# A change to a kernel

A Trainium2 kernel in raw Bass. Each change is traced through the code before it is run; then its result is given, and at the end why.

## The inputs

From the reference program:

~~~python
D_MODEL = 1024
BATCH = 1
SEQ = 512
DEPTH = 1
GRID_W = 64
CTX_LEN = 256
N_HEADS = 8
QK_NOPE_DIM = 64
QK_ROPE_DIM = 32
V_HEAD_DIM = 64
Q_LORA_RANK = 384
KV_LORA_RANK = 256
ROPE_THETA = 10000.0
CONV_DIM = 512
CONV_WIDTH = 3
D_FF = 2816
Q_BLOCK = 128
EPS = 1e-6
ATTN_DIM = N_HEADS * V_HEAD_DIM
KV_END = KV_LORA_RANK
KR_END = KV_END + QK_ROPE_DIM
Q_END = KR_END + Q_LORA_RANK
CX_END = Q_END + CONV_DIM
CB_END = CX_END + CONV_DIM
CC_END = CB_END + CONV_DIM
GA_END = CC_END + D_MODEL
GC_END = GA_END + D_MODEL
IN_COLS = GC_END
kernel_name = 'hybrid_mla_shortconv_convffn_dit_block'
_drawn_inputs = setup_inputs
def setup_inputs(seed: int = 0) -> dict:
    key = jax.random.key(seed)
    ks = jax.random.split(key, 24)
    L, D = DEPTH, D_MODEL
    def nrm(k, shape, fan_in, gain=1.0):
        return jax.random.normal(k, shape, jnp.float32) * (gain * fan_in ** -0.5)
    def norm_gain(k, shape):
        return 1.0 + 0.05 * jax.random.normal(k, shape, jnp.float32)
    def bias(k, shape):
        return 0.02 * jax.random.normal(k, shape, jnp.float32)
    return {
        'x': jax.random.normal(ks[0], (BATCH, SEQ, D), jnp.float32),
        'c': jax.random.normal(ks[1], (BATCH, D), jnp.float32),
        'ctx': jax.random.normal(ks[2], (BATCH, CTX_LEN, D), jnp.float32),
        'c_ctx': jax.random.normal(ks[3], (D,), jnp.float32),
        'w_ada': nrm(ks[4], (L, D, 6 * D), D, 0.5),
        'b_ada': bias(ks[5], (L, 6 * D)),
        'norm1_g': norm_gain(ks[6], (L, D)),
        'w_in': nrm(ks[7], (L, D, IN_COLS), D),
        'q_norm_g': norm_gain(ks[8], (L, Q_LORA_RANK)),
        'kv_norm_g': norm_gain(ks[9], (L, KV_LORA_RANK)),
        'w_uq': nrm(ks[10], (L, Q_LORA_RANK, N_HEADS * (QK_NOPE_DIM + QK_ROPE_DIM)), Q_LORA_RANK),
        'w_ukv': nrm(ks[11], (L, KV_LORA_RANK, N_HEADS * (QK_NOPE_DIM + V_HEAD_DIM)), KV_LORA_RANK),
        'conv_w': nrm(ks[12], (L, CONV_WIDTH, CONV_DIM), CONV_WIDTH),
        'conv_b': bias(ks[13], (L, CONV_DIM)),
        'w_attn_out': nrm(ks[14], (L, ATTN_DIM, D), ATTN_DIM),
        'w_conv_out': nrm(ks[15], (L, CONV_DIM, D), CONV_DIM),
        'w_o': nrm(ks[16], (L, D, D), D),
        'norm2_g': norm_gain(ks[17], (L, D)),
        'w_up': nrm(ks[18], (L, D, 2 * D_FF), D),
        'ffn_conv_w': nrm(ks[19], (L, CONV_WIDTH, 2 * D_FF), CONV_WIDTH),
        'ffn_conv_b': bias(ks[20], (L, 2 * D_FF)),
        'w_down': nrm(ks[21], (L, D_FF, D), D_FF),
        'final_g': norm_gain(ks[22], (D,)),
    }
def setup_inputs(seed=0):
    import zlib
    import numpy as np
    out = dict(_drawn_inputs(seed))
    spreads = {}
    factors = {'ctx': 8.0,
     'c_ctx': 4.159,
     'norm1_g': 3.045,
     'q_norm_g': 8.0,
     'kv_norm_g': 8.0,
     'w_uq': 4.16,
     'conv_b': 26.147,
     'norm2_g': 3.579,
     'ffn_conv_b': 8.0}
    for name, (base, spread) in spreads.items():
        noise = np.random.default_rng([zlib.crc32(name.encode()), seed]).standard_normal(out[name].shape)
        drawn = base * np.exp(spread * noise) if base else spread * noise
        out[name] = __import__('jax').numpy.asarray(drawn.astype(out[name].dtype))
    for name, factor in factors.items():
        out[name] = (out[name] * factor).astype(out[name].dtype)
    return out
~~~

## The kernel

This version passes the check below. Parts that the changes do not touch are left out, as marked.

~~~python
from contextlib import ExitStack
import numpy as np
import concourse.bass as bass
from concourse import mybir
F32 = mybir.dt.float32
F32R = mybir.dt.float32r
ACT = mybir.ActivationFunctionType
ALU = mybir.AluOpType
AX = mybir.AxisListType
P = 128
D = 1024
T = 512
# ... lines 13 to 18 left out
QR, KVR = 384, 256
CONV = 512
FF = 2816
# ... lines 22 to 29 left out
GA_END = CC_END + D
DT = D // P
QT, KVT, CT, FT = QR // P, KVR // P, CONV // P, FF // P
# ... lines 33 to 35 left out
SLOTS = 4
# ... lines 37 to 39 left out
R_C, R_CC, R_BADA, R_N1, R_N2, R_FG = 0, 8, 16, 64, 72, 80
R_QG = 88
R_KVG = R_QG + QT
R_CB = R_KVG + KVT
R_CW = R_CB + CT
R_END0 = R_CW + 3 * CT
R_FW = P
R_FB = R_FW + 6 * FT
R_END = R_FB + 2 * FT
U_ADA = 0
CTX_SUM_AT = R_END + 16
U_KR = U_ADA + 2 * DT - 4
U_UQ = (U_KR + 2, U_KR + 3, U_KR + 5, U_KR + 6)
U_CX0, U_CC0 = U_KR + 4, U_KR + 7
U_V = U_KR + 8
U_N = U_V + 1
U_CONV = U_N + 1
U_MERGE = U_CONV + 3 * CT - 2
U_O = U_MERGE + 3 * DT
U_UP = U_O + DT
U_DOWN = U_UP + 2 * FT
U_ALL = U_DOWN + FT
H2_ORDER = (0, 4, 1, 5, 2, 6, 3, 7)
CHUNK = 2 * P
CHUNKS = D // CHUNK
LATENT_BANK = (0, 1, 2, 4, 6)
LOWER_BANK, UPPER_BANK = (4, 6, 0, 4, 5, 5), (5, 1, 7, 5, 7, 7)
CONV_TURNS = ((0, 2, 0, 12), (0, 2, 12, 12)) + tuple(
    (j, n, at, size) for j in range(1, CT) for n, size in ((0, 8), (1, 8), (2, 6)) for at in range(0, 3 * DT, size))
# ... lines 69 to 74 stand in the diff
def build(nc, x, c, ctx, c_ctx, w_ada, b_ada, norm1_g, w_in, q_norm_g, kv_norm_g, w_uq, w_ukv, conv_w,
          conv_b, w_attn_out, w_conv_out, w_o, norm2_g, w_up, ffn_conv_w, ffn_conv_b, w_down, final_g,
          rope_tab, out):
    stack = ExitStack()
    with stack:
        def sem(name):
            return stack.enter_context(nc.semaphore(name))
        def sb(name, shape, dt=F32, scope=stack):
            return scope.enter_context(nc.sbuf_tensor(name, shape, dt))
        raw = sb("raw", [P, RAW, UNIT])
        whi = sb("whi", [P, SLOTS, UNIT], F32R)
        wlo = sb("wlo", [P, SLOTS, UNIT], F32R)
        hhi = sb("hhi", [P, DT, T], F32R)
        hlo = sb("hlo", [P, DT, T], F32R)
        work = sb("work", [P, 6, T])
        tab = sb("tab", [P, T])
        ident = sb("ident", [P, P])
        ones = sb("ones", [P, P])
        eps = sb("eps", [P, 1])
        prm = sb("prm", [P, R_END])
        mod = sb("mod", [P, 6 * DT])
        shift = sb("shift", [P, 2, DT])
        gain0 = sb("gain0", [P, DT])
        gain = sb("gain", [P, 3, DT])
        cvec = sb("cvec", [P, DT, 2])
        sel = sb("sel", [4, 2])
        small = sb("small", [P, 32])
        early = ExitStack()
        xt = sb("xt", [P, TT, D], scope=early)
# ... lines 104 to 117 left out
        sb("gap5", [P, TT * D + 2 * DT * KVR + SLOTS * UNIT], scope=first)
# ... lines 119 to 147 left out
        sb("gap4", [P, 2 * CT * T], scope=mrg)
        mhi = sb("mhi", [P, DT, T], F32R, scope=mrg)
        mlo = sb("mlo", [P, DT, T], F32R, scope=mrg)
        ada2 = sb("ada2", [P, 3, D], scope=mrg)
        sb("gap2", [P, 512], scope=mrg)
        adacc = sb("adacc", [P, 4 * D], scope=mrg)
        gbc = sb("gbc", [P, 2, D], scope=mrg)
        mrg.close()
        out_w = ExitStack()
        ohi = sb("ohi", [P, DT - SLOTS, D], F32R, scope=out_w)
        olo = sb("olo", [P, DT - SLOTS, D], F32R, scope=out_w)
# ... lines 159 to 162 left out
        x2 = sb("x2", [P, TT, D], scope=res)
        fgbc = sb("fgbc", [P, D], scope=res)
# ... lines 165 to 170 left out
        yo = sb("yo", [P, TT, D], scope=fin)
        fin.close()
        ps = stack.enter_context(nc.psum_tensor("ps", [P, 8, BANK], F32))
# ... lines 174 to 190 left out
        S = {}
        def s(name):
            if name not in S:
                S[name] = sem(name)
            return S[name]
# ... lines 196 to 220 left out
        def merge_tile(slot, d):
            view = raw[:, slot % RAW, :].rearrange("p (k n) -> p k n", n=P)
            return [(view[:, 0:CT, :], rows_of(w_attn_out, 0, CT, d * P, P)),
                    (view[:, CT:2 * CT, :], rows_of(w_conv_out, 0, CT, d * P, P))]
# ... lines 225 to 243 left out
        def views(u, slot):
# ... lines 245 to 252 left out
            if isinstance(u, int) and U_O + SLOTS <= u < U_UP:
                return plain(raw, slot % RAW), plain(ohi, slot), plain(olo, slot)
            return plain(raw, slot % RAW), plain(whi, slot), plain(wlo, slot)
        def split_hi(act, u, slot, free=None):
            arrived(act, u, slot)
            wait(act, w_used, u - SLOTS + 1 if free is None else free)
            rv, hv, _ = views(u, slot)
            for n, (r, h) in enumerate(zip(rv, hv)):
                ins = nc.scalar.activation(h, r, ACT.Copy)
            ins.then_inc(w_hi, 1)
        def split_lo(e, u, slot, engine=None):
# ... lines 264 to 321 left out
        def xn2(t):
            return flat[:, t % 3 * D:(t % 3 + 1) * D]
# ... lines 324 to 331 left out
        def _(sp):
# ... lines 333 to 335 left out
            small_loads = [
                (0, R_N2 - 16, norm2_g.rearrange("(r n) -> r n", n=P), DT),
# ... lines 338 to 340 left out
                (0, R_CB - 16, conv_b.rearrange("(r n) -> r n", n=P), CT),
                (0, R_CW - 16, conv_w.rearrange("k (r n) -> (k r) n", n=P), 3 * CT),
# ... lines 343 to 350 left out
            def ada_load(u):
# ... lines 352 to 360 left out
                for i in range(2):
                    r = (u % 4 * 2 + i) * P
                    src = w_ada[r:r + P, 0:2 * D].rearrange("p (g n) -> p g n", g=2)[:, :, at:at + CHUNK]
# ... lines 364 to 403 left out
                                  ukv[:, k, :, NOPE:]) for k in range(KVT)])
            slot = U_N % SLOTS
            load(sp, U_N, slot, [(raw[:, slot % RAW, k * 512:(k + 1) * 512].rearrange("p (h n) -> p h n", n=NOPE),
                                  ukv[:, k, :, 0:NOPE]) for k in range(KVT)])
            def load_ada2(n):
                k, g = n // 4, n % 4
                wait(sp, s("ada2_used"), n - 2)
                sp.dma_start(ada2[:, n % 3, :], w_ada[k * P:(k + 1) * P, (2 + g) * D:(3 + g) * D]).then_inc(s(f"ada2_loaded{n % 3}"), 16)
            conv_load(0, 2)
            for j in range(1, CT):
                for n in range(3):
                    conv_load(j, n)
            def gate_load(d, n):
                m = 3 * d + n
                load(sp, U_MERGE + m, m % SLOTS, merge_tile(m % SLOTS, d) if n == 2 else
                     column_tile(m % SLOTS, w_in, (CC_END, GA_END)[n] + d * P))
            for n in range(3):
                gate_load(0, n)
            sp.wait_ge(s("pv_ps"), 2 * HEADS)
            for n, at in enumerate((2 * D, 5 * D)):
                sp.dma_start(gbc[:, n, :], b_ada[at:at + D].partition_broadcast(P)).then_inc(s("gbc_loaded"), 16)
            for d in range(DT):
                for m in range(max(3, ADA_ADDS[d])):
                    if m < ADA_ADDS[d]:
                        load_ada2(sum(ADA_ADDS[:d]) + m)
                    if m < 3 and d + 1 < DT:
# ... lines 430 to 436 stand in the diff
                load(sp, U_O + k, k % SLOTS, row_tile(k % SLOTS, w_o, k))
            with sp.Fori(0, FT // 2) as i:
                for n in range(4):
                    load(sp, U_UP + 4 * i + n, n, column_tile(n, w_up, (n % 2) * FF + (2 * i + n // 2) * P))
            with sp.Fori(0, FT // 4) as i:
                for n in range(4):
                    load(sp, U_DOWN + 4 * i + n, n, row_tile(n, w_down, 4 * i + n))
            for k in range(FT // 4 * 4, FT):
                load(sp, U_DOWN + k, k % 4, row_tile(k % 4, w_down, k))
            for t in range(TT - 1):
                sp.wait_ge(s("y_gain"), t + 1)
                sp.dma_start(out[t * P:(t + 1) * P, :], yo[:, t, :]).then_inc(s("stored"), 16)
            for n, ready in ((1, "y_dve"), (0, "y_act")):
                sp.wait_ge(s(ready), 1)
                sp.dma_start(out[(TT - 1) * P:TT * P, n * 512:(n + 1) * 512],
                             yo[:, TT - 1, n * 512:(n + 1) * 512]).then_inc(s("stored"), 16)
            sp.wait_ge(s("stored"), 16 * (TT + 1))
        @block.gpsimd
        def _(pool):
            nc.gpsimd.memset(ident[:], 0.0).then_inc(s("consts"), 1)
            nc.gpsimd.memset(ones[:], 1.0).then_inc(s("consts"), 1)
            nc.gpsimd.memset(eps[:], EPS).then_inc(s("consts"), 1)
            pool.wait_ge(s("consts"), 3)
            nc.gpsimd.affine_select(out=ident[:], in_=ident[:], compare_op=ALU.not_equal, fill=1.0, base=0,
                                    pattern=[[-1, P]], channel_multiplier=1).then_inc(s("consts"), 1)
            nc.gpsimd.memset(chl[:].bitcast(F32), 0.0).then_inc(s("chl_zero"), 1)
# ... lines 463 to 467 left out
            def first_context_add(k):
                pool.wait_ge(s("ctx_part"), k + 1)
                wait(pool, s("first_ctx"), k - 1)
                nc.gpsimd.tensor_tensor(out=first_ctx, in0=context_part(0) if k == 1 else first_ctx, in1=context_part(k),
                                        op=ALU.add).then_inc(s("first_ctx"), 1)
# ... lines 473 to 491 left out
            def keys_split(h):
# ... lines 493 to 495 left out
                if h > 0:
                    nc.gpsimd.tensor_scalar(khi[0:NOPE, h % 2, :], src, 1.0, None, ALU.mult).then_inc(s("k_hi"), 1)
# ... lines 498 to 540 left out
            conv_lo(CT - 1)
            split_lo(pool, U_MERGE + 3, 3)
            with pool.Fori(1, (U_O - U_MERGE) // 4 + 1) as i:
                for n in range(4):
                    split_lo(pool, U_MERGE + 4 * i + n, n)
            for k in range(SLOTS, DT):
                split_lo(pool, U_O + k, k - SLOTS)
            with pool.Fori(0, (U_DOWN - U_UP) // 4) as i:
                for n in range(4):
                    split_lo(pool, U_UP + 4 * i + n, n)
# ... lines 551 to 556 left out
            for t in range(TT - 1):
                pool.wait_ge(s("y_scaled"), t + 1)
                nc.gpsimd.tensor_tensor(out=yo[:, t, :], in0=yo[:, t, :], in1=fgbc[:], op=ALU.mult).then_inc(s("y_gain"), 1)
            pool.wait_ge(s("x3_sum"), 2 * TT - 1)
            nc.gpsimd.tensor_tensor(out=yo[:, TT - 1, 0:512], in0=x2[:, TT - 1, 0:512], in1=fgbc[:, 0:512],
                                    op=ALU.mult).then_inc(s("y_part0"), 1)
        @block.scalar
        def _(act):
# ... lines 565 to 581 left out
            def token_rms(t):
                act.wait_ge(s(f"x_loaded{t % TT}"), 16 * (t // TT + 1))
                wait(act, s("x_ssq"), t)
                nc.scalar.activation(flat[:, T:T + D], xt[:, t % TT, :], ACT.Square,
                                     accum_out=small[:, t:t + 1]).then_inc(s("x_ssq"), 1)
                act.wait_ge(s("x_ssq"), t + 1)
                nc.scalar.activation(small[:, 8 + t:9 + t], small[:, t:t + 1], ACT.Sqrt, bias=eps[:, 0:1],
                                     scale=1.0 / D).then_inc(s("x_rms"), 1)
# ... lines 590 to 592 left out
            def ada_hi(u):
                split_hi(act, u, u % SLOTS)
# ... lines 595 to 604 left out
            def stream_hi(n):
# ... lines 606 to 610 left out
                nc.scalar.activation(to[:, k, :], xnT[:, k, lo:hi], ACT.Identity, bias=shift[:, g, k:k + 1],
                                     scale=gain[:, g, k:k + 1]).then_inc(s("h_hi"), 1)
# ... lines 613 to 646 left out
            for u in (U_KR, U_KR + 1):
                split_hi(act, u, u % SLOTS)
# ... lines 649 to 659 left out
            for m in range(QT):
                act.wait_ge(s("lat_ps"), m + 1)
                nc.scalar.activation(work[:, 3 + m, :], ps[:, m, :], ACT.Square).then_inc(s("p_sq"), 1)
                nc.scalar.activation(cqhi[:, m, :], ps[:, m, :], ACT.Copy, scale=prm[:, R_QG + m:R_QG + m + 1]).then_inc(s("cq_hi"), 1)
# ... lines 664 to 666 left out
            for u in U_UQ[0:2]:
                split_hi(act, u, u % SLOTS)
# ... lines 669 to 673 left out
            split_hi(act, U_CX0, U_CX0 % SLOTS)
            def latent_rms():
# ... lines 676 to 679 left out
                split_hi(act, U_UQ[2], U_UQ[2] % SLOTS)
# ... lines 681 to 684 left out
            def conv_mid(j):
                act.wait_ge(s("c_prod"), j + 1)
                wait(act, s("z_lo"), j)
                nc.scalar.activation(conv_y, conv_x(j), ACT.Identity, bias=prm[:, R_CB + j:R_CB + j + 1],
                                     scale=prm[:, R_CW + CT + j:R_CW + CT + j + 1]).then_inc(s("c_mid"), 1)
# ... lines 690 to 693 left out
            for h in range(HEADS):
# ... lines 695 to 704 left out
                if h in (1, 3, 4, 5):
                    u = {1: U_UQ[3], 3: U_CC0, 4: U_V, 5: U_N}[h]
                    split_hi(act, u, u % SLOTS)
# ... lines 708 to 710 left out
            for n in range(2):
                split_hi(act, U_CONV + n, (U_CONV + n) % SLOTS)
# ... lines 713 to 745 left out
            for g in range(HEADS * TT):
# ... lines 747 to 762 left out
                if g in SPLIT_AT:
                    split_hi(act, U_CONV + SPLIT_AT[g], (U_CONV + SPLIT_AT[g]) % SLOTS)
                if g in X_AT:
                    conv_x_copy(X_AT[g])
                if g in MID_AT:
                    conv_mid(MID_AT[g])
                if g in Z_AT:
                    conv_hi(Z_AT[g])
            output_part(HEADS - 1)
            output_hi(HEADS - 1)
            conv_hi(CT - 1)
            split_hi(act, U_MERGE + 3, 3)
            for d in range(DT):
                b, w = 4 * (d % 2), 3 * (d % 2)
                for n in range(3):
                    m = 3 * d + n
                    if n < 2:
                        used(act, U_MERGE + m)
                        if d == 0:
                            act.wait_ge(s("z_lo"), CT)
                            act.wait_ge(s("o_lo"), HEADS)
                        wait(act, s("m_lo"), d - 1)
                        nc.scalar.activation(work[:, w + n, :], ps[:, b + n, :], ACT.Sigmoid).then_inc(s("g_sig"), 1)
                    else:
                        act.wait_ge(s("m_sum"), d + 1)
                        nc.scalar.activation(mhi[:, d, :], work[:, w + 2, :], ACT.Copy).then_inc(s("m_hi"), 1)
                    split_hi(act, U_MERGE + m + 4, m % SLOTS)
# ... lines 790 to 796 stand in the diff
                if t == 0:
                    act.wait_ge(s("m_lo"), DT)
                wait(act, s("x2T_ps"), t - 2)
                nc.scalar.activation(xn2(t), x2[:, t, :], ACT.Square, accum_out=small[:, t:t + 1]).then_inc(s("x2_sq"), 1)
                act.wait_ge(s("x2_sq"), t + 1)
                nc.scalar.activation(small[:, 4 + t:5 + t], small[:, t:t + 1], ACT.Sqrt, bias=eps[:, 0:1],
                                     scale=1.0 / D).then_inc(s("x2_rms"), 1)
            def normed2(t):
                act.wait_ge(s("x2_rinv"), t + 1)
                nc.scalar.activation(xn2(t), x2[:, t, :], ACT.Copy, scale=small[:, 8 + t:9 + t]).then_inc(s("x2_xn"), 1)
            def h2_hi(n, i):
                k = H2_ORDER[i]
                lo, hi = HALVES[n]
                act.wait_ge(s("h2_vd" if k < 4 else "h2_va"), DT // 2 * n + i // 2 + 1)
                nc.scalar.activation(hhi[:, k, lo:hi], h2v[:, k, :], ACT.Copy).then_inc(s("h2_hi"), 1)
            def h2_values(n, i):
                k = H2_ORDER[i]
                if i == 1:
                    act.wait_ge(s("x2T_ps"), 2 * n + 2)
                    wait(act, s("h2_lo"), DT * n)
                nc.scalar.activation(h2_v(k), h2_in(k), ACT.Identity, bias=mod[:, 3 * DT + k:3 * DT + k + 1],
                                     scale=gain[:, 2, k:k + 1]).then_inc(s("h2_va"), 1)
# ... lines 819 to 824 stand in the diff
                        rms2(t)
                        normed2(t)
                for i in range(0, DT, 2):
                    h2_values(n, i + 1)
                    h2_hi(n, i)
                    h2_hi(n, i + 1)
            def up(i, first):
                for jj in range(2):
                    j = 2 * i + jj
                    for n in range(2):
                        used(act, U_UP + 2 * j + n)
                        if first and jj == 0:
                            act.wait_ge(s("h2_lo"), 2 * DT)
                        if not (first and jj < 2):
                            act.wait_ge(s("f_prod"), j - 1)
                        nc.scalar.activation(work[:, 3 * jj + n, :], ps[:, (4 if first else 0) + 2 * jj + n, :], ACT.Identity,
                                             bias=col(prm, R_FB + n * FT + j),
                                             scale=col(prm, R_FW + 2 * FT + n * FT + j)).then_inc(s("up_mid"), 1)
                        split_hi(act, U_UP + 4 * i + 2 * jj + n + 4, 2 * jj + n)
                    act.wait_ge(s("up_gate"), 2 * j + 2)
                    nc.scalar.activation(work[:, 3 * jj, :], work[:, 3 * jj, :], ACT.Silu).then_inc(s("up_silu"), 1)
                    act.wait_ge(s("f_prod"), j + 1)
                    nc.scalar.activation(at1(fhi, j), work[:, 3 * jj + 2, :], ACT.Copy).then_inc(s("f_hi"), 1)
            up(0, True)
            with act.Fori(1, FT // 2) as i:
                up(i, False)
            with act.Fori(0, (FT - 4) // 4) as i:
                for n in range(4):
                    split_hi(act, U_DOWN + 4 + 4 * i + n, n)
            for k in range(4 + (FT - 4) // 4 * 4, FT):
                split_hi(act, U_DOWN + k, k % 4)
            nc.scalar.activation(small[:, 31:32], eps[:, 0:1], ACT.Sqrt).then_inc(s("table"), 1)
            for t in range(TT - 1):
# ... lines 858 to 862 left out
                nc.scalar.activation(small[:, 4 + t:5 + t], small[:, t:t + 1], ACT.Sqrt, bias=eps[:, 0:1],
                                     scale=1.0 / D).then_inc(s("x3_rms"), 1)
# ... lines 865 to 870 left out
            nc.scalar.activation(small[:, 13:14], small[:, 12:13], ACT.Identity, bias=eps[:, 0:1], scale=1.0 / D).then_inc(s("x3_base"), 1)
            act.wait_ge(s("x3_sum"), 2 * t + 2)
            nc.scalar.activation(junk[:, 512:D], x2[:, t, 512:D], ACT.Square, accum_out=small[:, t:t + 1]).then_inc(s("x3_sq"), 1)
            act.wait_ge(s("x3_base"), 1)
            act.wait_ge(s("x3_sq"), TT + 1)
            nc.scalar.activation(small[:, 4 + t:5 + t], small[:, t:t + 1], ACT.Sqrt, bias=small[:, 13:14],
                                 scale=1.0 / D).then_inc(s("x3_rms"), 1)
# ... lines 878 to 881 left out
        def _(dve):
            dve.wait_ge(s("chl_hi"), 1)
            nc.vector.tensor_tensor(out=chl[:, :, 2:4], in0=cvec[:], in1=chl[:, :, 0:2].bitcast(F32), op=ALU.subtract).then_inc(s("chl_lo"), 1)
            nc.vector.tensor_tensor(out=sel[:], in0=ident[0:4, 0:2], in1=ident[0:4, 2:4], op=ALU.add).then_inc(s("sel"), 1)
            def first_token(k):
                dve.wait_ge(ada_loaded[k // 2], 32)
                if k == 0:
                    nc.vector.tensor_scalar(ps[:, 3, :], first_part(k), cvec[:, k, 0:1], None, ALU.mult).then_inc(s("first_x"), 1)
                else:
                    dve.wait_ge(s("first_x"), k)
                    nc.vector.scalar_tensor_tensor(out=first_x if k == DT - 1 else ps[:, 3, :], in0=first_part(k),
                                                   scalar=cvec[:, k, 0:1], in1=ps[:, 3, :], op0=ALU.mult, op1=ALU.add).then_inc(s("first_x"), 1)
# ... lines 894 to 896 left out
            def token_scale(t, m, bank, done):
# ... lines 898 to 900 left out
                nc.vector.tensor_tensor(out=xnT[:, m:m + 4, t * P:(t + 1) * P], in0=ps[:, bank, :].rearrange("p (k n) -> p k n", n=P),
                                        in1=rows, op=ALU.mult).then_inc(s(done), 1)
# ... lines 903 to 906 left out
            def first_mods(j):
                dve.wait_ge(s("cols1_ps"), j + 1)
                nc.vector.tensor_scalar(shift[:, 0:1, j], ps[:, 3, j:j + 1], prm[:, R_BADA + j:R_BADA + j + 1], None,
                                        ALU.add).then_inc(s("mods1"), 1)
                nc.vector.tensor_scalar(gain[:, 0:1, j], ps[:, 3, 2 + j:3 + j], prm[:, R_N1 + j:R_N1 + j + 1],
                                        gain0[:, j:j + 1], ALU.mult, ALU.add).then_inc(s("mods1"), 1)
            def first_mods_context():
                dve.wait_ge(s("prm_ps"), 2)
                for j in range(2):
                    at = CTX_SUM_AT + j
                    nc.vector.tensor_scalar(shift[:, 1:2, j], ps[:, 7, at:at + 1], prm[:, R_BADA + j:R_BADA + j + 1], None,
                                            ALU.add).then_inc(s("mods1_ctx"), 1)
                    nc.vector.tensor_scalar(gain[:, 1:2, j], ps[:, 7, at + 2:at + 3], prm[:, R_N1 + j:R_N1 + j + 1],
                                            gain0[:, j:j + 1], ALU.mult, ALU.add).then_inc(s("mods1_ctx"), 1)
# ... lines 921 to 924 left out
            def token_norm(t):
# ... lines 926 to 928 left out
                nc.vector.tensor_scalar(xt[:, t % TT, :], xt[:, t % TT, :], small[:, 24 + t:25 + t], None, ALU.mult).then_inc(s("x_norm"), 1)
            def ada_lo(u):
                split_lo(dve, u, u % SLOTS, nc.vector)
            def mods1(c_):
                dve.wait_ge(s("cols1_ps"), c_ + 2)
                for j in range(2):
                    k = 2 * c_ + j
                    nc.vector.tensor_scalar(shift[:, :, k], ps[:, 3, 2 * j:2 * j + 2], prm[:, R_BADA + k:R_BADA + k + 1], None,
                                            ALU.add).then_inc(s("mods1"), 1)
                    nc.vector.tensor_scalar(gain[:, 0:2, k], ps[:, 3, 4 + 2 * j:6 + 2 * j], prm[:, R_N1 + k:R_N1 + k + 1],
                                            gain0[:, k:k + 1], ALU.mult, ALU.add).then_inc(s("mods1"), 1)
            def stream_value(n):
# ... lines 941 to 945 left out
                nc.vector.tensor_scalar(ht[:, n % 2, 0:hi - lo], xnT[:, k, lo:hi], gain[:, g, k:k + 1],
                                        shift[:, g, k:k + 1], ALU.mult, ALU.add).then_inc(s("h_t"), 1)
# ... lines 948 to 956 left out
            nc.vector.tensor_copy(prm[:, R_BADA:R_N2], ps[:, 7, 0:R_N2 - R_BADA]).then_inc(s("prm"), 1)
            dve.wait_ge(s("prm"), 1)
            nc.vector.scalar_tensor_tensor(out=gain0[:], in0=prm[:, R_BADA + DT:R_BADA + 2 * DT], scalar=1.0, in1=prm[:, R_N1:R_N1 + DT],
                                           op0=ALU.add, op1=ALU.mult).then_inc(s("gain0"), 1)
# ... lines 961 to 983 left out
            for c_ in range(1, CHUNKS):
                for u in range(4 * c_ - 4, 4 * c_):
                    ada_lo(u)
                if c_ == 2:
                    dve.wait_ge(s("prm_ps"), 2)
                    nc.vector.tensor_copy(prm[:, R_N2:R_END0], ps[:, 7, R_N2 - R_BADA:R_END0 - R_BADA]).then_inc(s("prm"), 1)
                    nc.vector.tensor_copy(prm[:, R_FW:R_END], ps[:, 7, R_FW:R_END]).then_inc(s("prm"), 1)
# ... lines 991 to 1002 left out
            for m in range(QT):
                dve.wait_ge(s("cq_hi"), m + 1)
                nc.vector.scalar_tensor_tensor(out=cqlo[:, m, :], in0=ps[:, m, :], scalar=prm[:, R_QG + m:R_QG + m + 1],
                                               in1=cqhi[:, m, :].bitcast(F32), op0=ALU.mult, op1=ALU.subtract).then_inc(s("cq_lo"), 1)
                if m >= 1:
                    dve.wait_ge(s("p_sq"), m + 1)
                    wait(dve, s("q_sum"), m - 1)
                    nc.vector.tensor_tensor(out=work[:, 3, :], in0=work[:, 3, :], in1=work[:, 3 + m, :], op=ALU.add).then_inc(s("q_sum"), 1)
# ... lines 1011 to 1014 left out
            nc.vector.tensor_tensor(out=kr_ps[NOPE:QK, :], in0=kr_ps[NOPE:QK, :], in1=tab[NOPE:QK, :], op=ALU.mult).then_inc(s("kr"), 1)
            dve.wait_ge(s("p_sq"), QT + 2)
            nc.vector.tensor_tensor(out=sqk[0], in0=sqk[0], in1=sqk[1], op=ALU.add).then_inc(s("k_ssq"), 1)
            used(dve, U_KR + 1)
            nc.vector.tensor_tensor(out=tmp, in0=kr_ps[QK:P, :], in1=tab[QK:P, :], op=ALU.mult).then_inc(s("kr"), 1)
            nc.vector.tensor_copy(kr[:, T:K], kr_ctx[NOPE:QK, :]).then_inc(s("kr"), 1)
            dve.wait_ge(s("kr"), 3)
            nc.vector.tensor_tensor(out=kr[:, 0:T], in0=kr_ps[NOPE:QK, :], in1=tmp, op=ALU.add).then_inc(s("kr"), 1)
# ... lines 1023 to 1036 left out
            for h in range(HEADS):
# ... lines 1038 to 1040 left out
                for n, (r, at) in enumerate(((r1, NOPE), (r2, QK))):
                    nc.vector.tensor_tensor(out=r, in0=ps[at:at + ROPE, QUERY_BANK[h % 3], :], in1=tab[at:at + ROPE, :],
                                            op=ALU.mult).then_inc(s("q_rope"), 1)
# ... lines 1044 to 1047 left out
                nc.vector.tensor_tensor(out=qval(h)[NOPE:QK, :], in0=r1, in1=r2, op=ALU.add).then_inc(s("q_rope"), 1)
                if h == 1:
# ... lines 1050 to 1054 left out
                    nc.vector.tensor_scalar(q_scale, q_scale, SCALE, None, ALU.mult).then_inc(s("q_rinv"), 1)
                if h in (1, 2):
                    rotary_key_split(h - 1)
                if 3 <= h < 3 + KVT:
                    m = h - 3
                    dve.wait_ge(s("k_spread"), 1)
                    nc.vector.scalar_tensor_tensor(out=ckraw[:, m, :], in0=ckraw[:, m, :], scalar=prm[:, R_KVG + m:R_KVG + m + 1],
                                                   in1=wide(4), op0=ALU.mult, op1=ALU.mult).then_inc(s("ck_t"), 1)
# ... lines 1063 to 1067 left out
            def conv_product(j):
                used(dve, conv_unit(j, 1))
                dve.wait_ge(s("c_x"), j + 1)
                nc.vector.tensor_tensor(out=conv_x(j), in0=ps[:, 7, :], in1=conv_x(j), op=ALU.mult).then_inc(s("c_prod"), 1)
            def conv_taps(j):
                dve.wait_ge(s("c_mid"), j + 1)
                nc.vector.scalar_tensor_tensor(out=conv_y[:, 1:T], in0=conv_x(j)[:, 0:T - 1], scalar=prm[:, R_CW + j:R_CW + j + 1],
                                               in1=conv_y[:, 1:T], op0=ALU.mult, op1=ALU.add).then_inc(s("c_tap"), 1)
                dve.wait_ge(s("c_tap"), 2 * j + 1)
                nc.vector.scalar_tensor_tensor(out=conv_y[:, 0:T - 1], in0=conv_x(j)[:, 1:T],
                                               scalar=prm[:, R_CW + 2 * CT + j:R_CW + 2 * CT + j + 1],
                                               in1=conv_y[:, 0:T - 1], op0=ALU.mult, op1=ALU.add).then_inc(s("c_tap"), 1)
            def conv_gate(j):
                dve.wait_ge(s("c_tap"), 2 * j + 2)
                used(dve, conv_unit(j, 2))
                nc.vector.tensor_tensor(out=conv_y, in0=ps[:, 7, :], in1=conv_y, op=ALU.mult).then_inc(s("c_z"), 1)
# ... lines 1084 to 1086 left out
            def maxima(g):
# ... lines 1088 to 1092 left out
                nc.vector.tensor_tensor(out=neg_bias(g), in0=top, in1=q_scale[:, g % TT:g % TT + 1], op=ALU.mult).then_inc(s("nbias"), 1)
            def normalize(g):
# ... lines 1095 to 1097 left out
                nc.vector.tensor_scalar(probs(g), probs(g), inv_sum(g), None, ALU.mult).then_inc(s("p_norm"), 1)
            def output_value(h):
                r = slice((h % 2) * VDIM, (h % 2 + 1) * VDIM)
                dve.wait_ge(s("o_part"), h + 1)
                nc.vector.tensor_tensor(out=work[r, 0, :], in0=ps[0:VDIM, 6, :], in1=work[r, 0, :], op=ALU.add).then_inc(s("o_val"), 1)
# ... lines 1103 to 1116 left out
                nc.vector.tensor_tensor(out=ptlo[:, 4:KT, t * P:(t + 1) * P],
                                        in0=ps[:, 5, 0:K - 4 * P].rearrange("p (k n) -> p k n", n=P),
                                        in1=pthi[:, 4:KT, t * P:(t + 1) * P].bitcast(F32), op=ALU.subtract).then_inc(s("pt_lo"), 1)
                if t == 0 and h % 2 == 0:
                    keys_lo(h + 1)
                if t == 1 and h >= 1:
                    output_value(h - 1)
                if g in PRODUCT_AT:
                    conv_product(PRODUCT_AT[g])
                if g in TAPS_AT:
                    conv_taps(TAPS_AT[g])
                if g in GATE_AT:
                    conv_gate(GATE_AT[g])
            output_value(HEADS - 1)
            def ada2_add(n):
                k, gg = n // 4, n % 4 * D
                dve.wait_ge(s(f"ada2_loaded{n % 3}"), 16 * (n // 3 + 1))
                if k == 0:
                    nc.vector.tensor_scalar(adacc[:, gg:gg + D], ada2[:, n % 3, :], cvec[:, k, 0:1], None, ALU.mult).then_inc(s("ada2_used"), 1)
                else:
                    dve.wait_ge(s("ada2_used"), n - 3)
                    nc.vector.scalar_tensor_tensor(out=adacc[:, gg:gg + D], in0=ada2[:, n % 3, :], scalar=cvec[:, k, 0:1],
                                                   in1=adacc[:, gg:gg + D], op0=ALU.mult, op1=ALU.add).then_inc(s("ada2_used"), 1)
            def gate_rows():
                dve.wait_ge(s("gbc_loaded"), 32)
                for n in range(4):
# ... lines 1143 to 1154 stand in the diff
                    nc.vector.tensor_tensor(out=work[:, w + n, :], in0=ps[:, b + 2 + n, :], in1=work[:, w + n, :],
                                            op=ALU.mult).then_inc(s("m_prod"), 1)
                dve.wait_ge(s("m_prod"), 2 * d + 2)
                wait(dve, s("m_lo"), d - 1)
                nc.vector.tensor_tensor(out=work[:, w + 2, :], in0=work[:, w, :], in1=work[:, w + 1, :],
                                        op=ALU.add).then_inc(s("m_sum"), 1)
# ... lines 1161 to 1172 stand in the diff
                    dve.wait_ge(s("gbc_sum"), 4)
                    dve.wait_ge(s("x2_loaded"), 16 * TT)
                dve.wait_ge(s("o_ps"), 2 * t + n + 1)
                nc.vector.tensor_tensor(out=ps[:, 2 * t + n, :], in0=ps[:, 2 * t + n, :], in1=gbc[:, 0, h], op=ALU.mult).then_inc(s("x2_mul"), 1)
                dve.wait_ge(s("x2_mul"), 2 * t + n + 1)
                nc.vector.tensor_tensor(out=x2[:, t, h], in0=ps[:, 2 * t + n, :], in1=x2[:, t, h], op=ALU.add).then_inc(s("x2_sum"), 1)
            def inverse_rms2(t):
                dve.wait_ge(s("x2_rms"), t + 1)
                nc.vector.reciprocal(small[:, 8 + t:9 + t], small[:, 4 + t:5 + t]).then_inc(s("x2_rinv"), 1)
            def h2_values(n, i):
                k = H2_ORDER[i]
                if i == 0:
                    dve.wait_ge(s("mods2"), 2)
                    dve.wait_ge(s("x2T_ps"), 2 * n + 2)
                    wait(dve, s("h2_lo"), DT * n)
                nc.vector.tensor_scalar(h2_v(k), h2_in(k), gain[:, 2, k:k + 1], mod[:, 3 * DT + k:3 * DT + k + 1],
                                        ALU.mult, ALU.add).then_inc(s("h2_vd"), 1)
            def h2_lo(n, i):
                k = H2_ORDER[i]
                lo, hi = HALVES[n]
                dve.wait_ge(s("h2_hi"), DT * n + i + 1)
                nc.vector.tensor_tensor(out=hlo[:, k, lo:hi], in0=h2v[:, k, :], in1=hhi[:, k, lo:hi].bitcast(F32),
                                        op=ALU.subtract).then_inc(s("h2_lo"), 1)
            for t in range(2):
                for n in range(2):
                    residual(t, n)
# ... lines 1199 to 1213 left out
            def up(i, first):
                for jj in range(2):
                    j = 2 * i + jj
                    for n in range(2):
                        u, p = work[:, 3 * jj + n, :], ps[:, (4 if first else 0) + 2 * jj + n, :]
                        dve.wait_ge(s("up_mid"), 2 * j + n + 1)
                        nc.vector.scalar_tensor_tensor(out=u[:, 1:T], in0=p[:, 0:T - 1], scalar=col(prm, R_FW + n * FT + j),
                                                       in1=u[:, 1:T], op0=ALU.mult, op1=ALU.add).then_inc(s("up_gate" if n == 0 else "up_val"), 1)
                        dve.wait_ge(s("up_gate" if n == 0 else "up_val"), 2 * j + 1)
                        nc.vector.scalar_tensor_tensor(out=u[:, 0:T - 1], in0=p[:, 1:T], scalar=col(prm, R_FW + 4 * FT + n * FT + j),
                                                       in1=u[:, 0:T - 1], op0=ALU.mult, op1=ALU.add).then_inc(s("up_gate" if n == 0 else "up_val"), 1)
# ... lines 1225 to 1228 left out
                    nc.vector.tensor_tensor(out=work[:, 3 * jj + 2, :], in0=work[:, 3 * jj, :], in1=work[:, 3 * jj + 1, :],
                                            op=ALU.mult).then_inc(s("f_prod"), 1)
# ... lines 1231 to 1236 left out
            def last_residual(t, n):
                h = slice(n * 512, (n + 1) * 512)
                dve.wait_ge(s("d_ps"), 2 * t + n + 1)
                nc.vector.tensor_tensor(out=ps[:, 2 * t + n, :], in0=ps[:, 2 * t + n, :], in1=gbc[:, 1, h], op=ALU.mult).then_inc(s("x3_mul"), 1)
                dve.wait_ge(s("x3_mul"), 2 * t + n + 1)
                nc.vector.tensor_tensor(out=x2[:, t, h], in0=ps[:, 2 * t + n, :], in1=x2[:, t, h], op=ALU.add).then_inc(s("x3_sum"), 1)
# ... lines 1243 to 1250 left out
            t, h = TT - 1, slice(512, D)
            dve.wait_ge(s("fgbc_loaded"), 16)
            dve.wait_ge(s("x3_sum"), 2 * TT)
            nc.vector.tensor_tensor(out=yo[:, t, h], in0=x2[:, t, h], in1=fgbc[:, h], op=ALU.mult).then_inc(s("y_part1"), 1)
# ... lines 1255 to 1257 left out
            nc.vector.tensor_scalar(yo[:, t, h], yo[:, t, h], small[:, 8 + t:9 + t], None, ALU.mult).then_inc(s("y_dve"), 1)
        @block.tensor
        def _(pe):
# ... lines 1261 to 1266 left out
            def token_columns(t):
# ... lines 1268 to 1271 left out
                if t == 2:
                    pe.wait_ge(s("prm"), 1)
# ... lines 1274 to 1279 left out
                if t == TT:
                    pe.wait_ge(s("prm"), 3)
# ... lines 1282 to 1297 left out
            def first_sums(j):
# ... lines 1299 to 1302 left out
                for m in (j, 2 + j):
                    last = pe.matmul(ps[:, 3, m:m + 1], first_x[:, m * P:(m + 1) * P], ones[:, 0:1], start=True, stop=True)
# ... lines 1305 to 1310 left out
            def late_columns():
# ... lines 1312 to 1319 left out
                for m in range(4):
                    at = CTX_SUM_AT + m
                    last = pe.matmul(ps[:, 7, at:at + 1], first_ctx[:, m * P:(m + 1) * P], ones[:, 0:1], start=True, stop=True)
# ... lines 1323 to 1339 left out
            n = R_N2 - R_BADA
# ... lines 1341 to 1390 left out
            def latent_sums():
                pe.wait_ge(s("q_sum"), QT - 1)
                for t in range(TT):
                    pe.matmul(ps[:, 6, t:t + 1], work[:, 3, t * P:(t + 1) * P], ones[:, 0:1], start=True, stop=True)
                pe.wait_ge(s("k_ssq"), 1)
                for t in range(KT):
                    last = pe.matmul(ps[:, 6, 8 + t:9 + t], sqk[0][:, t * P:(t + 1) * P], ones[:, 0:1], start=True, stop=True)
# ... lines 1398 to 1507 left out
                                         stop=kt == KT - 1 and n == 1)
                if part == 1:
                    last.then_inc(s("pv_ps"), 1)
            scores(0)
            scores(1)
            conv_piece(*CONV_TURNS[0])
            for g in range(HEADS * TT):
                h, t = g // TT, g % TT
                if t == 3 and h % 2 == 0 and h + 2 < HEADS:
                    keys(h // 2 + 1, 0)
                    keys(h // 2 + 1, 1)
                if g + 2 < HEADS * TT:
                    scores(g + 2)
                if t == 3:
                    output(h, 0, 0)
                if t == 0 and h >= 1:
                    output(h - 1, 0, 1)
                transposes(g)
                if t == 0 and h >= 1:
                    output(h - 1, 1, 0)
                if t == 1 and h >= 1:
                    output(h - 1, 1, 1)
                if g > 0:
                    conv_piece(*CONV_TURNS[g])
            output(HEADS - 1, 0, 1)
# ... lines 1533 to 1542 stand in the diff
                    pe.wait_ge(s("p_exp"), HEADS * TT)
                elif d == 1:
                    pe.wait_ge(s("pt_lo"), HEADS * TT)
                    pe.wait_ge(s("o_val"), HEADS)
                    pe.wait_ge(s("c_z"), CT)
                wait(pe, s("m_prod"), 2 * d - 2)
                for n in range(2):
# ... lines 1550 to 1557 stand in the diff
                if d == 0:
                    pe.wait_ge(s("z_lo"), CT)
                    pe.wait_ge(s("o_lo"), HEADS)
                for n in range(2):
# ... lines 1562 to 1572 stand in the diff
                return mm3(pe, ps[:, 2 * t + n, :], (mhi[:, k, tok], mlo[:, k, tok]), w, k == 0, k == DT - 1)
            def normed_T(t):
                pe.wait_ge(s("x2_xn"), t + 1)
                if t < 2:
                    pe.wait_ge(s("x2_sum"), 4)
                else:
                    pe.wait_ge(s("h2_vd"), DT // 2)
                    pe.wait_ge(s("h2_va"), DT // 2)
                for m in range(DT):
                    last = pe.transpose(ps[:, 2 * (m // 4) + t % 2, m % 4 * P:(m % 4 + 1) * P], xn2(t)[:, m * P:(m + 1) * P], ident[:])
                last.then_inc(s("x2T_ps"), 1)
            for k in range(5):
                unit(U_O + k)
# ... lines 1586 to 1595 stand in the diff
            unit(U_O + DT - 1)
            pe.wait_ge(s("m_lo"), DT)
            for t in range(TT):
                for n in range(2):
                    for k in range(5, DT):
                        last = out_rows(k, t, n)
                        if (t, n) == (TT - 1, 1) and k < DT - 1:
                            last.then_inc(w_used, k - 4)
                    last.then_inc(s("o_ps"), 1)
                    if (t, n) in ((2, 1), (3, 0)):
                        normed_T(t - 2)
            def up_half(m, n, i):
                k, (lo, hi) = H2_ORDER[i], HALVES[n]
                return mm3(pe, ps[:, 4 + m, lo:hi], (tile_of(whi, m, k), tile_of(wlo, m, k)), (hhi[:, k, lo:hi], hlo[:, k, lo:hi]),
                           i == 0, i == DT - 1)
            def up(i):
                for jj in range(2):
                    j = 2 * i + jj
                    for n in range(2):
                        m = 2 * jj + n
                        pe.wait_ge(w_lo, U_UP + 4 * i + m + 1)
                        pe.wait_ge(s("up_gate" if n == 0 else "up_val"), 2 * j - 2)
                        project(pe, ps[:, m, :], m, hhi, hlo).then_inc(w_used, 1)
            pe.wait_ge(s("x2_sum"), 6)
            for i in range(DT):
                pe.wait_ge(s("h2_lo"), i + 1)
                for m in range(2):
                    if i == 0:
                        unit(U_UP + m)
                    up_half(m, 0, i)
            for m in range(2, 4):
                unit(U_UP + m)
# ... lines 1628 to 1679 left out
def kernel(**inputs):
# ... lines 1681 to 1692 left out
    args.append(nc.dram_tensor("out_dram", (T, D), F32, kind="ExternalOutput").ap())
    build(nc, *args)
    r = run_bass_kernel_spmd(nc, [arrays], core_ids=[0])
    return r.results[0]["out_dram"].reshape(1, T, D)
~~~

## The check

Each version is built for the chip and then run in the instruction-level simulator with its race detector on. The run must end, and the outputs must be finite and agree with the reference within bounds. A version can fail by a data race, a semaphore race, a deadlock, NaN or inf, wrong values, a read of memory that it has not written, or a refusal by the build. The simulator fills memory that was never written with NaN and refuses most reads of bytes that still belong to an earlier tile. The race detector takes semaphore waits and drains, with what follows from them, as order. Queue order serves between TensorE's matmuls and transposes, except in the row-tile case below; on another engine it does not order a compute instruction's write after an earlier compute instruction's read, whatever the distance. It also counts as data races, when nothing orders them, two engines on one PSUM bank and 32-partition quadrant, reads included; two matmuls from different row tiles of one tiling mode into one bank and quadrant; and two Pool instructions in which different Q7 cores both read or both write the same 16 partitions, the cores being counted from each operand's start partition. A wait on an engine's compute instruction covers its earlier compute instructions. Most reads of SBUF or PSUM bytes last written under another tensor's name are refused, padding included.

## Change 1, to the kernel above

~~~diff
--- before.py
+++ after.py
@@ -69,6 +69,7 @@
 X_AT, PRODUCT_AT, MID_AT = {4: 1, 14: 2, 24: 3}, {7: 1, 17: 2, 27: 3}, {8: 1, 17: 2, 27: 3}
 TAPS_AT, GATE_AT, Z_AT = {9: 1, 18: 2, 28: 3}, {1: 0, 11: 1, 21: 2, 31: 3}, {5: 0, 14: 1, 22: 2}
 ADA_ADDS = (5, 5, 5, 5, 4, 4, 4, 0)
+NORM2_SUMS = (0, 3, 6, 8, 10, 12, 14, 16)
 VALUE_BANK = (3, 4, 5, 0, 3, 4)
 QUERY_BANK = (1, 2, 0)
 SPLIT_AT = {1: 2, 4: 3, 7: 4, 10: 5, 13: 6, 16: 7, 19: 8, 22: 9, 25: 10, 28: 11, 30: 12}
@@ -430,7 +431,7 @@
                         gate_load(d + 1, m)
             for k in range(DT):
                 if k == 6:
-                    sp.wait_ge(s("cols2_ps"), 1)
+                    sp.wait_ge(s("gbc_ps"), 4)
                     for t in range(TT):
                         sp.dma_start(x2[:, t, :], x[t * P:(t + 1) * P, :]).then_inc(s("x2_loaded"), 16)
                     sp.dma_start(fgbc[:], final_g.partition_broadcast(P)).then_inc(s("fgbc_loaded"), 16)
@@ -790,7 +791,7 @@
             nc.scalar.activation(small[:, 30:31], eps[:, 0:1], ACT.Sqrt).then_inc(s("table"), 1)
             for k in range(SLOTS, DT):
                 split_hi(act, U_O + k, k - SLOTS, free=U_O)
-            for m in range(SLOTS):
+            for m in range(2):
                 split_hi(act, U_UP + m, m, free=U_O + m + 1)
             def rms2(t):
                 act.wait_ge(s("x2_sum"), 2 * t + 2)
@@ -819,6 +820,7 @@
             for t in range(2):
                 rms2(t)
                 normed2(t)
+                split_hi(act, U_UP + 2 + t, 2 + t, free=U_O + t + 3)
             for n in range(2):
                 if n == 1:
                     for t in range(2, TT):
@@ -1143,12 +1145,19 @@
                     g = gbc[:, n // 2, n % 2 * 512:(n % 2 + 1) * 512]
                     dve.wait_ge(s("gbc_ps"), n + 1)
                     nc.vector.tensor_tensor(out=g, in0=ps[:, n, :], in1=g, op=ALU.add).then_inc(s("gbc_sum"), 1)
+            def norm2_mods():
+                dve.wait_ge(s("cols2_ps"), 1)
+                nc.vector.tensor_tensor(out=mod[:, 3 * DT:5 * DT], in0=ps[:, 4, 0:2 * DT], in1=prm[:, R_BADA + 3 * DT:R_BADA + 5 * DT],
+                                        op=ALU.add).then_inc(s("mods2"), 1)
+                dve.wait_ge(s("mods2"), 1)
+                nc.vector.scalar_tensor_tensor(out=gain[:, 2, :], in0=mod[:, 4 * DT:5 * DT], scalar=1.0, in1=prm[:, R_N2:R_N2 + DT],
+                                               op0=ALU.add, op1=ALU.mult).then_inc(s("mods2"), 1)
             for d in range(DT):
                 b, w = 4 * (d % 2), 3 * (d % 2)
                 for m in range(ADA_ADDS[d]):
                     ada2_add(sum(ADA_ADDS[:d]) + m)
                 if d == DT - 1:
-                    gate_rows()
+                    norm2_mods()
                 for n in range(2):
                     used(dve, U_MERGE + 3 * d + 2)
                     dve.wait_ge(s("g_sig"), 2 * d + n + 1)
@@ -1161,12 +1170,7 @@
                 dve.wait_ge(s("m_hi"), d + 1)
                 nc.vector.tensor_tensor(out=mlo[:, d, :], in0=work[:, w + 2, :], in1=mhi[:, d, :].bitcast(F32),
                                         op=ALU.subtract).then_inc(s("m_lo"), 1)
-            dve.wait_ge(s("cols2_ps"), 1)
-            nc.vector.tensor_tensor(out=mod[:, 3 * DT:5 * DT], in0=ps[:, 0, 0:2 * DT], in1=prm[:, R_BADA + 3 * DT:R_BADA + 5 * DT],
-                                    op=ALU.add).then_inc(s("mods2"), 1)
-            dve.wait_ge(s("mods2"), 1)
-            nc.vector.scalar_tensor_tensor(out=gain[:, 2, :], in0=mod[:, 4 * DT:5 * DT], scalar=1.0, in1=prm[:, R_N2:R_N2 + DT],
-                                           op0=ALU.add, op1=ALU.mult).then_inc(s("mods2"), 1)
+            gate_rows()
             def residual(t, n):
                 h = slice(n * 512, (n + 1) * 512)
                 if t == 0 and n == 0:
@@ -1533,10 +1537,17 @@
             for part in range(2):
                 output(HEADS - 1, 1, part)
             def gate_rows():
-                pe.wait_ge(s("ada2_used"), 4 * DT)
                 pe.wait_ge(s("m_prod"), 2 * DT - 2)
                 for n, at in enumerate((0, 512, 3 * D, 3 * D + 512)):
                     pe.matmul(ps[:, n, :], ones[:], adacc[:, at:at + 512], start=True, stop=True).then_inc(s("gbc_ps"), 1)
+            def norm2_sums(i):
+                if i == 0:
+                    pe.wait_ge(s("ada2_used"), 4 * DT)
+                    pe.wait_ge(s("g_sig"), 2 * DT - 1)
+                for m in range(NORM2_SUMS[i], NORM2_SUMS[i + 1]):
+                    last = pe.matmul(ps[:, 4, m:m + 1], adacc[:, D + m * P:D + (m + 1) * P], ones[:, 0:1], start=True, stop=True)
+                if i == DT - 2:
+                    last.then_inc(s("cols2_ps"), 1)
             for d in range(DT):
                 b = 4 * (d % 2)
                 if d == 0:
@@ -1550,8 +1561,6 @@
                     m = 3 * d + n
                     unit(U_MERGE + m)
                     project(pe, ps[:, b + n, :], m % SLOTS, hhi, hlo).then_inc(w_used, 1)
-                if d == DT - 1:
-                    gate_rows()
                 m = 3 * d + 2
                 slot = m % SLOTS
                 unit(U_MERGE + m)
@@ -1562,11 +1571,10 @@
                     for k in range(CT):
                         last = mm3(pe, ps[:, b + 2 + n, :], (tile_of(whi, slot, n * CT + k), tile_of(wlo, slot, n * CT + k)),
                                    (qhi[:, 2 * k + n, :], qlo[:, 2 * k + n, :]), k == 0, k == CT - 1)
+                        if d == DT - 1 and n * CT + k < DT - 1:
+                            norm2_sums(n * CT + k)
                 last.then_inc(w_used, 1)
-            pe.wait_ge(s("gbc_sum"), 1)
-            for m in range(2 * DT):
-                last = pe.matmul(ps[:, 0, m:m + 1], adacc[:, D + m * P:D + (m + 1) * P], ones[:, 0:1], start=True, stop=True)
-            last.then_inc(s("cols2_ps"), 1)
+            gate_rows()
             def out_rows(k, t, n):
                 tok = slice(t * P, (t + 1) * P)
                 w = tuple(t_[:, n * 512:(n + 1) * 512] for t_ in out_slot(k))
@@ -1586,10 +1594,10 @@
                 pe.wait_ge(s("m_lo"), k + 1)
                 for t in (2, 3, 0, 1):
                     if k == 0 and t == 2:
+                        pe.wait_ge(s("mods2"), 1)
                         pe.wait_ge(s("m_prod"), 2 * DT)
-                    if k == 0 and t == 0:
-                        pe.wait_ge(s("mods2"), 1)
-                        pe.wait_ge(s("gbc_sum"), 4)
+                    if k == 0 and t < 2:
+                        pe.wait_ge(s("gbc_sum"), 2 * t + 2)
                     for n in range(2):
                         last = out_rows(k, t, n)
                 last.then_inc(w_used, 1)
~~~

### Trace

1. The diff, hunk by hunk.
- Adds the table `NORM2_SUMS = (0, 3, 6, 8, 10, 12, 14, 16)`.
- Sync: the wait before the `x2` and `fgbc` loads becomes `gbc_ps` 4 instead of `cols2_ps` 1.
- Scalar: `split_hi` of `U_UP+2` and `U_UP+3` moves behind `normed2(0)` and `normed2(1)`.
- Vector: `norm2_mods()` (bank 4, `mod`, `gain[:, 2]`, `mods2`) runs at the head of d=7. `gate_rows()` (banks 0-3, `gbc`) moves behind the loop.
- PE: `norm2_sums` writes bank 4, columns 0-15, between the d=7 products. `gate_rows` moves behind the loop and loses its `ada2_used` wait. The `gbc_sum` 1 wait goes.
- PE `out_rows`: `mods2` 1 moves to t=2. `gbc_sum` becomes 2 for t=0 and 4 for t=1.

2. Table and loop counts. At d=7, `n * CT + k < DT - 1` admits i = 0..6. Trip 0 writes m = 0, 1, 2; trip 3 writes 8, 9; trip 6 writes 14, 15, and i = 6 = `DT - 2` gives `cols2_ps` its single increment. All 16 columns are covered, and index i+1 is at most 7 in a table of 8. The outer `last` remains the product matmul, because `last` and `m` inside the function are local. `w_used` keeps its count.

3. Does bank 4 still hold live data when the sums start? At d=7, b=4: gates go to banks 4 and 5, products to 6 and 7. Scalar reads bank 4 in the n=0 sigmoid, whose increment makes `g_sig` 2*7+0+1 = 15. `norm2_sums(0)` waits for `2 * DT - 1` = 15. The n=1 sigmoid may still run, but on bank 5. Vector reads only 6 and 7 for the products. Bank 4 is free.

4. Do the inserted matmuls damage the open group? Each uses `start=True` in bank 4. The Trainium skill's PSUM page says such a matmul clears written-bits only in its own bank and written quadrants, leaving data alone. The open product group is in bank 6 or 7, and each sum is one complete matmul, so neither loses anything. Operands are float32 `adacc` columns D..3D and `ones`, as in the removed block.

5. Is `adacc` complete? `ADA_ADDS` sums to 5*4 + 4*3 + 0 = 32, all issued by Vector before d=7. `norm2_sums(0)` waits for `ada2_used` 32. PE's later `gate_rows` inherits that order, so its dropped wait is covered.

6. Can this cycle? Vector at d=7 stops on `cols2_ps`. PE reaches i=6 needing `m_prod` 12, `ada2_used` 32 and `g_sig` 15. All three come without Vector's d=7 work: the scalar sigmoid needs PE unit 21 and `m_lo` 6, from Vector d=5. Scalar's preceding d=6 copy needs `m_sum` 7, from Vector d=6. No edge comes back.

7. Vector `norm2_mods` reads `ps[:, 4, 0:16]` after `cols2_ps` 1. PE may meanwhile write banks 6 and 7, then 0-3. The next write to bank 4 is `out_rows` t=2, n=0, behind `mods2` 1, the increment of that read. One PSUM input and one SBUF input are legal. The second instruction waits for `mods2` 1 before reading `mod`, and raises it to 2.

8. PE `gate_rows` writes banks 0-3. The last users are the d=6 gates (0, 1) and products (2, 3). `m_prod` 14 means both d=6 products are read, and Vector waited for `g_sig` 14 before them, so the sigmoids are finished as well. d=7 touches none of these banks.

9. `out_rows` at k=0. t=2 and 3 write banks 4-7: bank 4 by step 7, banks 5-7 by `m_prod` 16, whose waits include `g_sig` 16. t=0 writes banks 0 and 1 after `gbc_sum` 2, that is n=0 and n=1 read. t=1 writes 2 and 3 after `gbc_sum` 4. Those increments come from Vector `gate_rows` after `m_lo` 8, which needs only scalar `m_hi` 8 and the products already issued. `gbc_ps` comes before `out_rows` on PE, so no cycle.

10. Sync's moved wait: might `x2` or `fgbc` land on bytes still read? `cols2_ps` now fires before PE's last `adacc` read, so it would no longer suffice; `gbc_ps` 4 is the last of those reads and follows every d=7 product, the sums and `ada2_used` 32. What the old chain also carried was Vector's d=6 `m_lo`, through `gbc_sum` 1. `mlo` stays live through `out_rows` while `x2` is filled, so `x2` cannot share its bytes; `work` and `gbc` likewise stay live. Units `U_O+6` and up load after this wait, and PE `gate_rows` needs none of them. No deadlock.

11. `ohi`/`olo` are filled after `free=U_O`, that is after the last product, while PE `gate_rows` now reads `adacc[0:D]` and `[3D:4D]` later than that. Do they overlap? The opening of `out_w`'s base is in left-out lines. `ohi` and `olo` come first there, contiguous, and are read together with `mhi`/`mlo`, so they cannot cross those. `adacc` lies beyond `mlo` and `ada2`, so a block starting below `mhi` stops before reaching it. The printed lines show no overlap.

12. Scalar's moved splits. t=0: `split_hi(U_UP+2, 2, free=U_O+3)`; t=1: `split_hi(U_UP+3, 3, free=U_O+4)`, equal to the old `U_O + m + 1`. `w_hi` order stays U_UP, +1, +2, +3. PE needs only units U_UP and U_UP+1 for `up_half` at m = 0 and 1. `normed_T(0)` needs `x2_xn` 1, raised before the first moved split, and that split needs a `w_used` value raised in the k<5 loop. Pool takes the units in order and no earlier PE step needs +2 or +3.

13. Later readers of the moved results. Vector `h2_values` waits for `mods2` 2. Scalar `h2_values` waits for `x2T_ps` 2, which follows `x2_sum` 4 on Vector, later in its queue than the `gain[:, 2]` write. `residual(0, 0)` waits for `gbc_sum` 4 before reading `gbc`. Each of these semaphores keeps one incrementing engine, so no wait can be met by a foreign increment.

14. Weighing. No fault follows from the printed lines. The riskiest new access is the `norm2_sums` write to bank 4 in mid-merge, closed by `pe.wait_ge(s("g_sig"), 2 * DT - 1)` before it and `pe.wait_ge(s("mods2"), 1)` ahead of the bank's reuse. The remaining doubt is the hidden layout around `x2`. The forecast is a pass.

Verdict before the run: it passes the check (chance of passing: 88 in 100).

### Result

The version passed the check. It also gave the right result on a Trainium2 chip.

## Why change 1 passed

A near version failed with a data race:

~~~text
RaceCondition: Single-core race (core 0)
WRITE(x2) without proper synchronization with prior op READ(adacc) which is PE instruction #1970, but this WRITE is only synchronized with PE instructions through #1969. The current op is SDMA packets on HWDGE queue of SP (qSPDynamicHW) engines 0,1,2,3,4,5,6,7,8,9,10,11,12,13,14,15 (#199 on engine 0).
Prior Instruction I-5694 :  PE Matmult wait:S[m_prod]>=14 out=[dt.float32@ps_set:[[4096, 128], [1, 512]]] in=[dt.float32@adacc_set:[[4096, 128], [1, 512]], dt.float32@ones_set:[[128, 128], [1, 128]]] start_tensor_calc=True stop_tensor_calc=True tile_size=(128, 128) tile_position=(0, 0)  update:S[gbc_ps]++1
[cut]
~~~

From that version to this one:

~~~diff
--- before.py
+++ after.py
@@ -432,5 +432,5 @@
             for k in range(DT):
                 if k == 6:
-                    sp.wait_ge(s("cols2_ps"), 1)
+                    sp.wait_ge(s("gbc_ps"), 4)
                     for t in range(TT):
                         sp.dma_start(x2[:, t, :], x[t * P:(t + 1) * P, :]).then_inc(s("x2_loaded"), 16)
~~~

The easiest place to break was the load of `x2`. Its bytes overlap `adacc`, as the message shows.

In the kernel before the change, PE ran `gate_rows` first and then the column sums, so `sp.wait_ge(s("cols2_ps"), 1)` covered every PE read of `adacc`. The change raises `cols2_ps` inside the d=7 products, at i = 6, and moves the four `gate_rows` matmuls behind the loop. Their increments now come last, so `sp.wait_ge(s("gbc_ps"), 4)` covers all four and everything PE issued earlier.

The near version differs only in keeping the `cols2_ps` wait. Its message names the write of `x2` against PE #1970, a matmul reading 512 columns of `adacc`, waiting for `m_prod` >= 14 and incrementing `gbc_ps`. That is the first `gate_rows` matmul. The write was ordered only through #1969, likely the last d=7 product, reached through the unit loads.

The rule comes from the check: a wait on an engine's compute instruction covers its earlier compute instructions, not later ones.

The new writes to bank 4 hold as well: `g_sig` 15 precedes them, and `mods2` 1 precedes the bank's reuse.

The trace in hindsight. The forecast was right. Step 10 decided it: it says that `cols2_ps` "now fires before PE's last `adacc` read", and that is the near version's race. One detail of step 7 is false, without effect on the forecast: after `cols2_ps` 1 only the bank 7 product at n=1, k=3 is left, so PE no longer writes bank 6 before banks 0-3. Recounted: 16 sum columns, 32 adds, `g_sig` 15 for the bank 4 sigmoid, `m_prod` 14 for the d=6 products, `gbc_sum` 2 and 4 for the two token tiles.

Step 11 rested on the left-out base of `out_w`. Step 10 reasoned about `x2`'s place without its printed base. The pass settles both doubts for the simulator, and the chip run gave the right result.

To carry over. When a change moves a semaphore's increment earlier on its engine, list every wait on it and check which later reads of overlaid memory the old position also covered.
